# A change to a kernel

A Trainium2 kernel in raw Bass for eight cores. Each change is traced through the code before it is run; then its result is given, and at the end why.

## The reference

~~~python
import math
import jax, jax.numpy as jnp
from jax import lax
import numpy as np
D_MODEL = 1024
BATCH = 4
SEQ = 4096
DEPTH = 1
D_MIX = D_MODEL
W_A = D_MIX // 2
W_B = D_MIX - W_A
CHUNK = 128
HEADS_A = 8
DH_A = W_A // HEADS_A
SPATIAL_INIT_STD = 0.02
S5_GROUP = 16
S5_GROUPS = W_B // S5_GROUP
S5_STATE = 64
DT_MIN = 1e-3
DT_MAX = 1e-1
N_EXPERT_GROUPS = 4
EXPERTS_PER_GROUP = 8
TOP_K = 2
D_EXPERT = 256
PLE_DIM = 256
EPS = 1e-6
kernel_name = "hymba_gmlp_s5_hmoe_block"
def rmsnorm(x, g):
    xf = x.astype(jnp.float32)
    y = xf * lax.rsqrt(jnp.mean(xf * xf, axis=-1, keepdims=True) + EPS)
    return (y * g.astype(jnp.float32)).astype(x.dtype)
def gmlp_mixer(u, v, sgu_gain, w_s, b_s):
    bsz, seq, _ = u.shape
    u = jax.nn.gelu(u)
    v = rmsnorm(jax.nn.gelu(v), sgu_gain)
    v = v.reshape(bsz, seq // CHUNK, CHUNK, HEADS_A, DH_A)
    mask = jnp.tril(jnp.ones((CHUNK, CHUNK), dtype=v.dtype))
    z = jnp.einsum('hts,bcshd->bcthd', w_s * mask, v) + b_s.T[None, None, :, :, None]
    return u * z.reshape(bsz, seq, W_A)
def s5_mixer(s, a_re, a_im, log_dt, b_re, b_im, c_re, c_im, d_skip, w_glu, b_glu):
    dtype = s.dtype
    f32 = jnp.float32
    bsz, seq, _ = s.shape
    sf = s.astype(f32)
    lam = lax.complex(a_re.astype(f32), a_im.astype(f32))
    dt = jnp.exp(log_dt.astype(f32))[:, None]
    a_bar = jnp.exp(lam * dt)
    b_mat = lax.complex(b_re.astype(f32), b_im.astype(f32))
    b_bar = ((a_bar - 1.0) / lam)[..., None] * b_mat
    ug = sf.reshape(bsz, seq, S5_GROUPS, S5_GROUP).astype(jnp.complex64)
    bu = jnp.einsum('gpc,bsgc->bsgp', b_bar, ug)
    a_seq = jnp.broadcast_to(a_bar, bu.shape)
    def combine(left, right):
        a_l, b_l = left
        a_r, b_r = right
        return a_r * a_l, a_r * b_l + b_r
    _, states = lax.associative_scan(combine, (a_seq, bu), axis=1)
    c_mat = lax.complex(c_re.astype(f32), c_im.astype(f32))
    y = jnp.einsum('gcp,bsgp->bsgc', c_mat, states).real.reshape(bsz, seq, W_B)
    y = jax.nn.gelu(y + d_skip.astype(f32) * sf)
    gl = y @ w_glu.astype(f32) + b_glu.astype(f32)
    out = gl[..., :W_B] * jax.nn.sigmoid(gl[..., W_B:])
    return out.astype(dtype)
def hier_moe(xn, w_coarse, b_coarse, w_fine, b_fine, w_gate_e, w_up_e, w_down_e):
    bsz, seq, d = xn.shape
    n = bsz * seq
    xt = xn.reshape(n, d)
    xf = xt.astype(jnp.float32)
    pc = jax.nn.softmax(xf @ w_coarse.astype(jnp.float32) + b_coarse.astype(jnp.float32), axis=-1)
    g_sel = jnp.argmax(pc, axis=-1)
    p_g = jnp.max(pc, axis=-1)
    lf_all = jnp.einsum('nd,gde->nge', xf, w_fine.astype(jnp.float32)) + b_fine.astype(jnp.float32)
    lf = jnp.take_along_axis(lf_all, g_sel[:, None, None], axis=1)[:, 0]
    pf = jax.nn.softmax(lf, axis=-1)
    top_v, top_i = lax.top_k(pf, TOP_K)
    top_w = top_v / jnp.sum(top_v, axis=-1, keepdims=True) * p_g[:, None]
    comb_e = jnp.sum(jax.nn.one_hot(top_i, EXPERTS_PER_GROUP, dtype=jnp.float32) * top_w[..., None], axis=1)
    comb = (jax.nn.one_hot(g_sel, N_EXPERT_GROUPS, dtype=jnp.float32)[:, :, None] * comb_e[:, None, :]).astype(xt.dtype)
    y = jnp.zeros((n, d), dtype=xt.dtype)
    for g in range(N_EXPERT_GROUPS):
        h = jax.nn.silu(jnp.einsum('nd,edf->nef', xt, w_gate_e[g])) * jnp.einsum('nd,edf->nef', xt, w_up_e[g])
        y = y + jnp.einsum('nef,efd->nd', h * comb[:, g, :, None], w_down_e[g])
    return y.reshape(bsz, seq, d)
def setup_inputs(seed: int = 0) -> dict:
    key = jax.random.key(seed)
    ks = iter(jax.random.split(key, 40))
    L, D = DEPTH, D_MODEL
    G, P, C = S5_GROUPS, S5_STATE, S5_GROUP
    NG, EPG, F = N_EXPERT_GROUPS, EXPERTS_PER_GROUP, D_EXPERT
    nrm = lambda shape, std: jax.random.normal(next(ks), shape, jnp.float32) * std
    gain = lambda shape: 1.0 + nrm(shape, 0.02)
    n_idx = jnp.arange(P, dtype=jnp.float32)
    return {
        "x": nrm((BATCH, SEQ, D), 1.0),
        "p": nrm((L, BATCH, SEQ, PLE_DIM), 1.0),
        "norm1": gain((L, D)),
        "w_in": nrm((L, D, 2 * W_A + W_B), D ** -0.5),
        "sgu_norm": gain((L, W_A)),
        "w_spatial": nrm((L, HEADS_A, CHUNK, CHUNK), SPATIAL_INIT_STD),
        "b_spatial": gain((L, HEADS_A, CHUNK)),
        "a_re": -0.5 + nrm((L, G, P), 0.01),
        "a_im": math.pi * n_idx[None, None, :] + nrm((L, G, P), 0.01),
        "log_dt": jax.random.uniform(next(ks), (L, G), jnp.float32, math.log(DT_MIN), math.log(DT_MAX)),
        "b_re": nrm((L, G, P, C), (2 * C) ** -0.5),
        "b_im": nrm((L, G, P, C), (2 * C) ** -0.5),
        "c_re": nrm((L, G, C, P), (2 * P) ** -0.5),
        "c_im": nrm((L, G, C, P), (2 * P) ** -0.5),
        "d_skip": nrm((L, W_B), 1.0),
        "w_glu": nrm((L, W_B, 2 * W_B), W_B ** -0.5),
        "b_glu": nrm((L, 2 * W_B), 0.02),
        "out_norm_a": gain((L, W_A)),
        "out_norm_b": gain((L, W_B)),
        "w_out": nrm((L, D_MIX, D), D_MIX ** -0.5),
        "norm2": gain((L, D)),
        "w_coarse": nrm((L, D, NG), D ** -0.5),
        "b_coarse": nrm((L, NG), 0.01),
        "w_fine": nrm((L, NG, D, EPG), D ** -0.5),
        "b_fine": nrm((L, NG, EPG), 0.01),
        "w_gate_e": nrm((L, NG, EPG, D, F), D ** -0.5),
        "w_up_e": nrm((L, NG, EPG, D, F), D ** -0.5),
        "w_down_e": nrm((L, NG, EPG, F, D), F ** -0.5),
        "norm3": gain((L, D)),
        "w_ple_gate": nrm((L, D, D), D ** -0.5),
        "w_ple_proj": nrm((L, PLE_DIM, D), PLE_DIM ** -0.5),
        "final_norm": gain((D,)),
    }
def reference(x, p, norm1, w_in, sgu_norm, w_spatial, b_spatial, a_re, a_im, log_dt,
              b_re, b_im, c_re, c_im, d_skip, w_glu, b_glu, out_norm_a, out_norm_b,
              w_out, norm2, w_coarse, b_coarse, w_fine, b_fine, w_gate_e, w_up_e,
              w_down_e, norm3, w_ple_gate, w_ple_proj, final_norm):
    h = x
    for i in range(DEPTH):
        hn = rmsnorm(h, norm1[i])
        proj = hn @ w_in[i]
        u = proj[..., :W_A]
        v = proj[..., W_A:2 * W_A]
        s = proj[..., 2 * W_A:]
        o_a = gmlp_mixer(u, v, sgu_norm[i], w_spatial[i], b_spatial[i])
        o_b = s5_mixer(s, a_re[i], a_im[i], log_dt[i], b_re[i], b_im[i], c_re[i], c_im[i],
                       d_skip[i], w_glu[i], b_glu[i])
        mix = jnp.concatenate([rmsnorm(o_a, out_norm_a[i]), rmsnorm(o_b, out_norm_b[i])], axis=-1)
        h = h + mix @ w_out[i]
        h = h + hier_moe(rmsnorm(h, norm2[i]), w_coarse[i], b_coarse[i], w_fine[i], b_fine[i],
                         w_gate_e[i], w_up_e[i], w_down_e[i])
        gate = jax.nn.sigmoid(rmsnorm(h, norm3[i]) @ w_ple_gate[i])
        h = h + gate * (p[i] @ w_ple_proj[i])
    return rmsnorm(h, final_norm)
~~~

## The kernel

This version passes the check below. Parts that the changes do not touch are left out, as marked.

~~~python
import math
import numpy as np
import ml_dtypes
from contextlib import ExitStack
import concourse.bass as bass
import concourse.mybir as mybir
from concourse.bass_utils import run_bass_kernel_spmd
F32 = mybir.dt.float32
BF16 = mybir.dt.bfloat16
I32 = mybir.dt.int32
AF = mybir.ActivationFunctionType
ALU = mybir.AluOpType
SAME_ENG_WAIT = True
N_DMA_SEMS = 124
DMA_CLS = {"hw": (0, 12), "sw": (12, 8), "w0": (20, 8), "wl": (28, 8), "gat": (36, 4), "sct": (40, 4), "out": (44, 8), "xgat": (52, 2), "xsct": (54, 2), "xwl": (56, 2)}
for _e in range(32):
    DMA_CLS[f"xg{_e}"] = (60 + 2 * _e, 1)
    DMA_CLS[f"xs{_e}"] = (61 + 2 * _e, 1)
NO_HALO = False
NE = 32
NB = 10
NBB = 7
NCOL = 152
NTAIL = 24
BASE = 16512
TOP = 229344
WSZ = 128 * 6144
EPS = 1e-6
NTOK = 2048
GELU = AF.Gelu_apprx_tanh
def _is_psum_key(k):
    if isinstance(k, tuple):
        k = k[0]
    return isinstance(k, str) and k.startswith("ps")
# ... lines 35 to 37 left out
    def __init__(self, ap, keys):
        self.ap = ap
        self.keys = tuple(keys) if isinstance(keys, (list, tuple)) else (keys,)
    def __getitem__(self, idx):
        return V(self.ap[idx], self.keys)
    def rk(self, *keys):
        return V(self.ap, keys)
    def re(self, pattern, **kw):
        return V(self.ap.rearrange(pattern, **kw), self.keys)
    def bc(self, shape):
        return V(self.ap.broadcast_to(list(shape)), self.keys)
    def us(self, d):
        return V(self.ap.unsqueeze(d), self.keys)
class Mem:
    def __init__(self, lo, hi):
        self.cur = lo
        self.hi = hi
    def take(self, shape, dtype):
        n = 4 if dtype in (F32, I32) else 2
        for d in shape[1:]:
            n *= d
        off = self.cur
        self.cur = off + (n + 31) // 32 * 32
        assert self.cur <= self.hi, (shape, self.cur, self.hi)
        return off
class Prog:
# ... lines 64 to 66 left out
        self.es = ExitStack()
# ... lines 68 to 76 left out
        self.last = {}
        self.dmas_since_barrier = []
    def tile(self, shape, dtype, key=None, es=None):
        self.uid += 1
        name = f"t{self.uid}"
        t = self.nc.alloc_sbuf_tensor_at(name, list(shape), dtype, offset=(es or self.mem).take(shape, dtype))
        return V(t[:], key or name)
    def ptile(self, shape, dtype, key=None, es=None):
        self.uid += 1
        name = f"p{self.uid}"
        t = (es or self.es).enter_context(self.nc.psum_tensor(name, list(shape), dtype))
        return V(t[:], key or name)
    def _s(self, k):
        s = self.st.get(k)
        if s is None:
            s = self.st[k] = {"w": [], "r": [], "war": [], "pw": [], "pr": [], "blk": None}
        if self.blk != s["blk"]:
            if self.blk is not None:
                s["pw"] = list(set(s["pw"] + s["w"]))
                s["pr"] = list(set(s["pr"] + s["r"] + s["war"]))
            s["blk"] = self.blk
        return s
    def add(self, eng, fn, reads=(), writes=(), pwrites=(), is_dma=False, extra_deps=(), cls=None):
        op = Op()
        op.eng = eng
        op.fn = fn
        op.signal = False
        op.seq = 0
        op.is_dma = is_dma
        op.idx = len(self.ops)
        op.blk = self.blk
        deps = set(extra_deps)
        for k in reads:
            s = self._s(k)
            deps.update(s["w"])
            deps.update(s["pw"])
            if _is_psum_key(k):
                for r_ in s["r"] + s["pr"]:
                    if self.ops[r_].eng != eng:
                        deps.add(r_)
            s["r"].append(op.idx)
        for k in writes:
            s = self._s(k)
            for part in ("r", "w", "war", "pr", "pw"):
                deps.update(s[part])
            s["w"] = [op.idx]
            s["r"] = []
            s["war"] = []
            if self.blk is None:
                s["pr"] = []
                s["pw"] = []
        for k in pwrites:
            s = self._s(k)
            if s["r"] or (self.blk is None and s["pr"]):
                s["war"] = list(set(s["r"] + s["w"]))
                s["r"] = []
                s["w"] = []
                if self.blk is None:
                    s["war"] = list(set(s["war"] + s["pr"] + s["pw"]))
                    s["pr"] = []
                    s["pw"] = []
            deps.update(s["pr"])
            deps.update(s["pw"])
            deps.update(s["war"])
            s["w"].append(op.idx)
        deps.discard(op.idx)
        if is_dma:
            cls = cls or ("sw" if eng == "pool" else "hw")
            base, cnt = DMA_CLS[cls]
            k = self.cls_n.get(cls, 0)
            self.cls_n[cls] = k + 1
            op.slot = base + k % cnt
            self.dma_uses[op.slot] += 1
            op.target = 16 * self.dma_uses[op.slot]
            if cls != "w0":
                self.dmas_since_barrier.append(op.idx)
        elif fn is not None:
            self.last[eng] = op.idx
        op.deps = deps
        self.ops.append(op)
        return op
    def barrier(self):
        deps = set(self.last.values()) | set(self.dmas_since_barrier)
        self.dmas_since_barrier = []
        for e in ("pe", "act", "dve", "pool", "sp"):
            self.add(e, None, extra_deps=deps)
        self.st = {k: v for k, v in self.st.items() if k in self.keep}
    def emit(self, final_wait_keys=()):
# ... lines 165 to 167 left out
        def skip_same(dop, op):
            return dop.eng == op.eng and (not op.is_dma) and (dop.eng == "pe" or not SAME_ENG_WAIT)
# ... lines 170 to 181 left out
        sems = {e: self.es.enter_context(nc.semaphore(f"sem_{e}")) for e in engs}
        dsem = [self.es.enter_context(nc.semaphore(f"dsem{i}")) for i in range(N_DMA_SEMS)]
        streams = {e: [op for op in ops if op.eng == e] for e in engs}
        def run(eng_name, eng):
            waited = {}
            def one(op):
# ... lines 188 to 205 left out
                for key, val in need.items():
                    if waited.get(key, 0) >= val:
                        continue
                    waited[key] = val
# ... lines 210 to 222 left out
            def note(op):
                nonlocal done_seq
                if op.is_dma:
                    done_dma[op.slot] = op.target
                elif op.signal:
                    done_seq = op.seq
# ... lines 229 to 261 left out
        with nc.Block() as block:
            @block.tensor
            def _(e):
                run("pe", e)
            @block.scalar
            def _(e):
                run("act", e)
            @block.vector
            def _(e):
                run("dve", e)
            @block.gpsimd
            def _(e):
                for most in (NTOK - 1, 2 * NTOK - 1):
                    self.bounds[most] = e.alloc_register(f"bound{most}")
                    e.reg_mov(self.bounds[most], most)
                run("pool", e)
            @block.sync
            def _(e):
                run("sp", e)
        self.es.close()
    def _rw(self, out, ins, pw):
        reads = []
        for x in ins:
            if isinstance(x, V):
                reads.extend(x.keys)
        if pw:
            return dict(reads=reads, pwrites=list(out.keys))
        return dict(reads=reads, writes=list(out.keys))
    @staticmethod
    def _a(x):
        return x.ap if isinstance(x, V) else x
    def tt(self, out, a, b, op, eng="dve", pw=False):
        self.add(eng, lambda e: e.tensor_tensor(out=out.ap, in0=a.ap, in1=b.ap, op=op), **self._rw(out, (a, b), pw))
    def ts(self, out, a, s1, op0, s2=None, op1=None, eng="dve", pw=False):
        kw = {}
        if op1 is not None:
            kw["op1"] = op1
        self.add(eng, lambda e: e.tensor_scalar(out=out.ap, in0=a.ap, scalar1=self._a(s1), scalar2=self._a(s2), op0=op0, **kw),
                 **self._rw(out, (a, s1, s2), pw))
    def stt(self, out, a, s, b, op0, op1, pw=False):
        self.add("dve", lambda e: e.scalar_tensor_tensor(out=out.ap, in0=a.ap, scalar=self._a(s), in1=b.ap, op0=op0, op1=op1),
                 **self._rw(out, (a, s, b), pw))
    def actf(self, out, a, func, scale=None, bias=None, accum=None, pw=False):
        kw = {}
        if scale is not None:
            kw["scale"] = self._a(scale)
        if bias is not None:
            kw["bias"] = self._a(bias)
        rw = self._rw(out, (a, scale, bias), pw)
        if accum is not None:
            kw["accum_out"] = accum.ap
            rw.setdefault("writes", [])
            rw["writes"] = list(rw["writes"]) + list(accum.keys)
        self.add("act", lambda e: e.activation(out=out.ap, in_=a.ap, func=func, **kw), **rw)
    def cp(self, out, a, eng="dve", pw=False):
        if eng == "act":
            self.add("act", lambda e: e.copy(out=out.ap, in_=a.ap), **self._rw(out, (a,), pw))
        else:
            self.add(eng, lambda e: e.tensor_copy(out=out.ap, in_=a.ap), **self._rw(out, (a,), pw))
    def mm(self, out, lhsT, rhs, start, stop):
        self.add("pe", lambda e: e.matmul(out.ap, lhsT=lhsT.ap, rhs=rhs.ap, start=start, stop=stop),
                 reads=list(lhsT.keys) + list(rhs.keys), pwrites=list(out.keys))
    def tr(self, out, a, ident):
        self.add("pe", lambda e: e.transpose(out=out.ap, in_=a.ap, identity=ident.ap),
                 reads=list(a.keys) + list(ident.keys), pwrites=list(out.keys))
    def scan(self, out, d0, d1, init):
        self.add("dve", lambda e: e.tensor_tensor_scan(out=out.ap, data0=d0.ap, data1=d1.ap, initial=self._a(init),
                                                        op0=ALU.mult, op1=ALU.add),
                 **self._rw(out, (d0, d1, init), True))
    def recip(self, out, a):
        self.add("dve", lambda e: e.reciprocal(out=out.ap, in_=a.ap), **self._rw(out, (a,), False))
    def dma(self, out, a, q="sp", pw=False, cls=None, **kw):
        oap = self._a(out)
        iap = self._a(a)
        rd = list(a.keys) if isinstance(a, V) else []
        wk = list(out.keys) if isinstance(out, V) else ["OUT"]
        which = dict(pwrites=wk) if (pw or not isinstance(out, V)) else dict(writes=wk)
        self.add(q, lambda e: e.dma_start(out=oap, in_=iap, **kw), reads=rd, is_dma=True, cls=cls, **which)
    def gather(self, out, table, idx, most, cls="gat"):
        self.add("pool", lambda e: e.indirect_dma_start(out=out.ap, out_offset=None, in_=table.ap,
                                                        in_offset=bass.IndirectOffsetOnAxis(ap=idx.ap, axis=0),
                                                        bounds_check=self.bounds[most], oob_is_err=False),
                 reads=list(table.keys) + list(idx.keys), writes=list(out.keys), is_dma=True, cls=cls)
    def scatter(self, table, idx, a, most, cls="sct"):
        self.add("pool", lambda e: e.indirect_dma_start(out=table.ap, out_offset=bass.IndirectOffsetOnAxis(ap=idx.ap, axis=0),
                                                        in_=a.ap, in_offset=None, bounds_check=self.bounds[most], oob_is_err=False),
                 reads=list(a.keys) + list(idx.keys), pwrites=list(table.keys), is_dma=True, cls=cls)
def pipeline(nt, stages, t0=0):
    ns = len(stages)
    for step in range(nt - t0 + ns - 1):
        for s_ in reversed(range(ns)):
            t = t0 + step - s_
            if t0 <= t < nt:
                stages[s_](t)
def build_program(nc):
    P = Prog(nc)
    I = {}
    def din(name, shape, dt=F32):
        I[name] = nc.dram_tensor(name, list(shape), dt, kind="ExternalInput").ap()
    din("x", [NTOK, 1024]); din("xprev", [NTOK, 1024]); din("p", [NTOK, 256])
    din("w_in", [1024, 1536]); din("w_glu", [512, 1024]); din("w_out", [1024, 1024])
    din("w_pg", [1024, 1024]); din("w_pp", [256, 1024])
    din("wall", [NE * WSZ])
    din("wr", [1024, 36]); din("br", [1, 36])
    din("gvec", [6, 1024])
    din("bsp", [128, 512]); din("wsT", [8, 128, 128]); din("maskS", [128, 128]); din("gT", [128, 8])
# ... lines 368 to 371 left out
    out_d = nc.dram_tensor("out", [NTOK, 1024], F32, kind="ExternalOutput").ap()
    xnd = V(nc.dram_tensor("xnd", [NTOK, 1024], BF16, kind="Internal").ap(), "xnd")
    hd = nc.dram_tensor("hd", [NTOK, 1024], F32, kind="Internal").ap()
    yd = V(nc.dram_tensor("yd", [2 * NTOK, 1024], F32, kind="Internal").ap(), "yd")
    P.mem = Mem(BASE, TOP)
    ident = P.tile([128, 128], F32, "ident")
    identb = P.tile([128, 128], BF16, "identb")
    P.dma(ident, I["ident"])
    P.cp(identb, ident)
    gbc = P.tile([128, 1024], F32, "gbc")
    mixTb = P.tile([128, 4, NTOK], BF16, "mixTb", es=Mem(TOP - 16384, TOP))
    HLO = P.mem.cur + 32
    es_t = Mem(HLO, TOP)
    wts = P.tile([128, 2, 16], F32, "wts", es=es_t)
    gidx = P.tile([128, NCOL], I32, "gidx", es=es_t)
    sidx = P.tile([128, NCOL], I32, "sidx", es=es_t)
    fl = P.tile([1, 32], I32, "fl", es=es_t)
    tfl = P.tile([1, 1], I32, "tfl", es=es_t)
    tend = P.tile([128, 32], F32, "tend", es=es_t)
    pcol = P.tile([128, 1], F32, "pcol", es=es_t)
    tsrc = P.tile([1, 32], I32, "tsrc", es=es_t)
    for e_ in range(NE):
        P.flags[("x", e_)] = fl[:, e_:e_ + 1]
    P.flags["tail"] = tfl
    HEND = es_t.cur
    def load_gain(row, n=1024, col0=0):
        P.dma(gbc[:, 0:n], I["gvec"][row:row + 1, col0:col0 + n].partition_broadcast(128).rearrange("p a n -> p (a n)"))
    nhalf = P.tile([128, 1], F32, "nhalf")
    P.add("dve", lambda e: e.memset(nhalf.ap, -0.5), writes=["nhalf"])
    def rstd_from_ss(ss, n, tmp, out):
        P.ts(tmp, ss, 1.0 / n, ALU.mult, s2=EPS, op1=ALU.add, eng="pool")
        P.tt(out, tmp, nhalf, ALU.pow, eng="pool")
    def norm_tm(src, dst_bf, scratch, ss, tmp, rstd, lo_bf=None, xf=None):
        P.actf(scratch, src, AF.Square, accum=ss)
        rstd_from_ss(ss, 1024, tmp, rstd)
        if lo_bf is None:
            P.stt(dst_bf, src, rstd, gbc, ALU.mult, ALU.mult)
        else:
            P.stt(xf, src, rstd, gbc, ALU.mult, ALU.mult)
            P.cp(dst_bf, xf, eng="act")
            P.tt(lo_bf, xf, dst_bf, ALU.subtract)
    es_a = Mem(HLO, TOP - 16384)
    sm = lambda shape, key=None, dt=F32: P.tile(shape, dt, key, es=es_a)
    NSEG = 64
    NCH = 128
    rho = P.tile([128, 16], F32, "rho", es=es_a)
    Rr = P.tile([128, 16, NSEG], F32, "Rr", es=es_a); Ri = P.tile([128, 16, NSEG], F32, "Ri", es=es_a)
    QTp = P.tile([128, 32, 2, 128], BF16, "QTp", es=es_a)
    MT = P.tile([128, 32, 128], BF16, "MT", es=es_a)
    PT = P.tile([128, 16, 2, 128], BF16, "PT", es=es_a)
    Wins = P.tile([128, 8, 512], BF16, "Wins", es=es_a)
    P.dma(Wins, I["w_in"][:, 1024:1536].rearrange("(c p) f -> p c f", p=128), q="pool")
    gT1 = P.tile([128, 8], F32, "gT1", es=es_a); P.dma(gT1, I["gT"])
    es_s = Mem(es_a.cur, es_a.hi)
    sm = lambda shape, key=None, dt=F32: P.tile(shape, dt, key, es=es_s)
# ... lines 427 to 434 left out
    def view(t, shape):
        n = 1
        for d in shape[1:]:
            n *= d
        v = t[:, 0:n]
        if len(shape) == 3:
            return v.re("p (a b) -> p a b", a=shape[1])
        if len(shape) == 4:
            return v.re("p (a b c) -> p a b c", a=shape[1], b=shape[2])
        return v
    def newt(shape=(128, 16)):
        return sm(list(shape))
    def cmul(orr, oi, ar, ai, br_, bi_, shape):
        t1, t2, t3, t4 = [view(t, shape) for t in ctmp]
        P.tt(t1, ar, br_, ALU.mult); P.tt(t2, ai, bi_, ALU.mult)
        P.tt(t3, ar, bi_, ALU.mult); P.tt(t4, ai, br_, ALU.mult)
        P.tt(orr, t1, t2, ALU.subtract, pw=True); P.tt(oi, t3, t4, ALU.add, pw=True)
    MAGIC = 12582912.0
# ... lines 453 to 464 left out
    for bit in (16, 8, 4, 2, 1):
        bsel = newt(); P.ts(bsel, mneg, float(1 - bit), ALU.add, s2=0.0, op1=ALU.max)
        bb = newt(); P.ts(bb, bsel, 1.0, ALU.min)
        m2_ = newt(); P.stt(m2_, bb, -float(bit), mneg, ALU.mult, ALU.add); mneg = m2_
# ... lines 469 to 475 left out
    def horner(coefs, u):
        acc = newt(); P.ts(acc, u, coefs[-1], ALU.mult)
        for c in reversed(coefs[1:-1]):
            nxt = newt(); P.stt(nxt, acc, c, u, ALU.add, ALU.mult); acc = nxt
        return acc
# ... lines 481 to 570 left out
    Wglu = P.tile([128, 4, 1024], BF16, "Wglu", es=es_a)
    P.dma(Wglu, I["w_glu"].rearrange("(c p) f -> p c f", p=128), q="pool")
    bglu_bc = P.tile([128, 1024], F32, "bglu_bc", es=es_a)
# ... lines 574 to 578 left out
    xT_blk = P.tile([128, 8, 1024], BF16, "xTblk", es=es_a)
    Zb2 = [P.tile([128, 32, 8, 16], BF16, f"Zb{i}", es=es_a) for i in range(2)]
    Ub2 = [P.tile([128, 32, 128], BF16, f"Ub{i}", es=es_a) for i in range(2)]
    T1 = P.tile([128, 8, NSEG], F32, "T1", es=es_a); T2 = P.tile([128, 8, NSEG], F32, "T2", es=es_a)
    TA = P.tile([128, 8, NSEG], F32, "TA", es=es_a); TB = P.tile([128, 8, NSEG], F32, "TB", es=es_a)
    Xr2 = [P.tile([128, 16, NCH + 1], BF16, f"Xr{i}", es=es_a) for i in range(2)]
    Xi2 = [P.tile([128, 16, NCH + 1], BF16, f"Xi{i}", es=es_a) for i in range(2)]
    xin_r = P.tile([128, 16], F32, "xin_r", es=es_a); xin_i = P.tile([128, 16], F32, "xin_i", es=es_a)
    P.add("dve", lambda e: e.memset(xin_r.ap, 0.0), writes=["xin_r"])
    P.add("dve", lambda e: e.memset(xin_i.ap, 0.0), writes=["xin_i"])
    ds2 = [P.tile([128, 8, 8, 16], BF16, f"ds_bf{i}", es=es_a) for i in range(2)]
    ypre2 = [P.tile([128, 8, 128], F32, f"ypre{i}", es=es_a) for i in range(2)]
    y_bf = P.tile([128, 8, 512], BF16, "y_bf", es=es_a)
    obn = y_bf
    xst = [P.tile([128, 1024], F32, f"xst{i}", es=es_a) for i in range(2)]
    xnb = [P.tile([128, 1024], BF16, f"xnb{i}", es=es_a) for i in range(4)]
    sq_scr = P.tile([128, 1024], BF16, "sq_scr", es=es_a)
    gas = [P.tile([128, 512], F32, f"ga{i}", es=es_a) for i in range(3)]
    gss = [P.tile([128, 512], F32, f"gs{i}", es=es_a) for i in range(3)]
    sst3 = [P.tile([128, 1], F32, f"ssg{i}", es=es_a) for i in range(3)]
    stmp3 = [P.tile([128, 1], F32, f"stg{i}", es=es_a) for i in range(3)]
    srs3 = [P.tile([128, 1], F32, f"srg{i}", es=es_a) for i in range(3)]
    sst = [P.tile([128, 1], F32, f"ss{i}", es=es_a) for i in range(2)]
    stmp = [P.tile([128, 1], F32, f"stmp{i}", es=es_a) for i in range(2)]
    srs = [P.tile([128, 1], F32, f"srs{i}", es=es_a) for i in range(2)]
    cr1 = P.tile([128, 8], F32, "cr1", es=es_a); cr2 = P.tile([128, 8], F32, "cr2", es=es_a)
# ... lines 605 to 610 left out
    def psN_q(q):
        return psN[:, q, :].rk(("psN", q // 2))
    def psN_bank(b_):
        return psN[:, 2 * b_:2 * b_ + 2, :].re("p a b -> p (a b)").rk(("psN", b_))
# ... lines 615 to 617 left out
        t0 = (blk % 2) * 1024
# ... lines 619 to 651 left out
    def A_level1(blk, halves=(0, 1)):
# ... lines 653 to 655 left out
        for hf in halves:
# ... lines 657 to 665 left out
            for seg in range(NCH // NSEG):
# ... lines 667 to 679 left out
                L = NSEG - 1
# ... lines 681 to 690 left out
    def A_out(blk, part):
        t0 = (blk % 2) * 1024
        zb = Zb2[blk % 2]; ub = Ub2[blk % 2]
        Xr = Xr2[blk % 2]; Xi = Xi2[blk % 2]
        yT = ub.re("p (ct j) c -> p ct j c", ct=4)
        if part == 0:
            for ct in range(4):
                def pY(hh, ct=ct):
                    return psZ[hh] if ct % 2 == 0 else (psAf if hh == 0 else psBf)[:, 0:512]
                ds_ = ds2[ct % 2]; yp_ = ypre2[ct % 2]
                for gl in range(8):
# ... lines 702 to 706 left out
                    P.mm(o, ub[:, g, :], MT[:, g, :], False, True)
                P.tt(ds_, zb[:, ct * 8:(ct + 1) * 8], dsk_bc[:, ct * 128:(ct + 1) * 128].re("p (g c) -> p g c", g=8).us(2).bc((128, 8, 8, 16)), ALU.mult, eng="pool")
                ypv = yp_.re("p j (g c) -> p g j c", g=8)
                for hh in range(2):
# ... lines 711 to 719 left out
        def pglu(j, hh):
            return (psZ[hh] if j % 2 == 0 else (psA if hh == 0 else psB)[:, 0, :])
        def g_s0(j):
            for hh in range(2):
                for ct in range(4):
                    P.mm(pglu(j, hh), yT[:, ct, j, :], Wglu[:, ct, hh * 512:(hh + 1) * 512], ct == 0, ct == 3)
        def g_s1(j):
            P.tt(gas[j % 3], pglu(j, 0), bglu_bc[:, 0:512], ALU.add)
            P.tt(gss[j % 3], pglu(j, 1), bglu_bc[:, 512:1024], ALU.add)
            P.actf(gss[j % 3], gss[j % 3], AF.Sigmoid)
        def g_s2(j):
            P.tt(gas[j % 3], gas[j % 3], gss[j % 3], ALU.mult)
            P.actf(sq_scr[:, 0:512], gas[j % 3], AF.Square, accum=sst3[j % 3])
            rstd_from_ss(sst3[j % 3], 512, stmp3[j % 3], srs3[j % 3])
        def g_s3(j):
            P.stt(obn[:, j, :], gas[j % 3], srs3[j % 3], gob_bc, ALU.mult, ALU.mult, pw=True)
        pipeline(8, [g_s0, g_s1, g_s2, g_s3])
        for ct in range(4):
            pq = psN_bank(ct % 2)
            for j in range(8):
                P.tr(pq[:, j * 128:(j + 1) * 128], obn[:, j, ct * 128:(ct + 1) * 128], identb)
            dst = mixTb[:, ct, t0:t0 + 1024].re("p (c j) -> p j c", j=8)
            P.cp(dst, pq.re("p (j c) -> p j c", j=8), eng="act", pw=True)
    if not NO_HALO:
        A_front(0)
        A_front(1)
        A_level1(0)
    A_front(2)
    if not NO_HALO:
        A_level1(1)
    A_front(3)
# ... lines 751 to 754 left out
    A_out(2, 1)
    A_out(3, 0)
    A_out(3, 1)
    P.barrier()
    es_ps.close()
    load_gain(0)
    es_b = Mem(HEND + NBB * 12288, TOP - 16384)
    Winuv = P.tile([128, 8, 1024], BF16, "Winuv", es=es_b)
    Winu = Winuv[:, :, 0:512].rk("Winu"); Winv = Winuv[:, :, 512:1024].rk("Winv")
    P.dma(Winu, I["w_in"][:, 0:512].rearrange("(c p) f -> p c f", p=128), q="pool")
    P.dma(Winv, I["w_in"][:, 512:1024].rearrange("(c p) f -> p c f", p=128), q="pool")
    Wout = P.tile([128, 8, 1024], BF16, "Wout", es=es_b)
    P.dma(Wout, I["w_out"].rearrange("(c p) f -> p c f", p=128), q="pool")
    wring = P.tile([128, NB * 6144], BF16, "wring", es=Mem(HEND, TOP))
    P.keep = {("W", k) for k in range(NB)}
    def wload(e_):
        k = e_ % NB
        P.dma(wring[:, k * 6144:(k + 1) * 6144].rk(("W", k)), I["wall"][e_ * WSZ:(e_ + 1) * WSZ].rearrange("(p n) -> p n", p=128),
              q="pool", cls="w0", max_dma_last_dim=8192)
    bsp = P.tile([128, 512], F32, "bsp", es=es_b); P.dma(bsp, I["bsp"])
    sgu_bc = P.tile([128, 512], F32, "sgu_bc", es=es_b)
    P.dma(sgu_bc, I["gvec"][5:6, 0:512].partition_broadcast(128).rearrange("p a n -> p (a n)"))
    goa_bc = P.tile([128, 512], F32, "goa_bc", es=es_b)
    P.dma(goa_bc, I["gvec"][4:5, 0:512].partition_broadcast(128).rearrange("p a n -> p (a n)"))
    wsTf = P.tile([128, 8, 128], F32, "wsTf", es=es_b)
    P.dma(wsTf, I["wsT"].rearrange("h s t -> s h t"))
    maskS = P.tile([128, 128], F32, "maskS", es=es_b); P.dma(maskS, I["maskS"])
    wsTb = P.tile([128, 8, 128], BF16, "wsTb", es=es_b)
    P.tt(wsTb, wsTf, maskS.us(1).bc((128, 8, 128)), ALU.mult)
    def ring(n, shape, dt, name):
        return [P.tile(shape, dt, f"{name}{i}", es=es_b) for i in range(n)]
# ... lines 786 to 791 left out
    sqb = P.tile([128, 1024], BF16, "sqb", es=es_b)
    NS = 3
# ... lines 794 to 803 left out
    def rstd3(j, t, n):
        rstd_from_ss(ssb[j][t % NS], n, stb[j][t % NS], srb[j][t % NS])
    def hdr(t):
        return V(hd[t * 128:(t + 1) * 128, :], ("hd", t))
    def b_s0(t):
        P.dma(xsb[t % 2], I["x"][t * 128:(t + 1) * 128, :])
        P.actf(sqb, xsb[t % 2], AF.Square, accum=ssb[0][t % NS])
        rstd3(0, t, 1024)
    def b_s1(t):
        P.stt(xnbt[t % 2], xsb[t % 2], srb[0][t % NS], gbc, ALU.mult, ALU.mult)
        for dc in range(8):
            P.tr(psTt[:, dc, :], xnbt[t % 2][:, dc * 128:(dc + 1) * 128], identb)
    def b_s1b(t):
        P.cp(xnTt[t % 2], psTt, eng="dve")
    def b_s2(t):
        for dc in range(8):
            P.mm(psU[t % 2], xnTt[t % 2][:, dc, :], Winu[:, dc, :], dc == 0, dc == 7)
        for dc in range(8):
            P.mm(psV, xnTt[t % 2][:, dc, :], Winv[:, dc, :], dc == 0, dc == 7)
    def b_s3(t):
        P.actf(vg[t % 2], psV, GELU)
        P.actf(ug[t % 3], psU[t % 2], GELU)
        P.actf(sqb[:, 0:512], vg[t % 2], AF.Square, accum=ssb[1][t % NS])
        rstd3(1, t, 512)
    def b_s4(t):
        P.stt(vbf[t % 2], vg[t % 2], srb[1][t % NS], sgu_bc, ALU.mult, ALU.mult)
        for hh in range(8):
            P.mm(psZ[:, hh * 64:(hh + 1) * 64], wsTb[:, hh, :], vbf[t % 2][:, hh * 64:(hh + 1) * 64], True, True)
    def b_s5(t):
        P.tt(oa[t % 2], psZ, bsp, ALU.add)
        P.tt(oa[t % 2], oa[t % 2], ug[t % 3], ALU.mult)
        P.actf(sqb[:, 0:512], oa[t % 2], AF.Square, accum=ssb[2][t % NS])
        rstd3(2, t, 512)
    def b_s6(t):
        P.stt(oan[t % 2], oa[t % 2], srb[2][t % NS], goa_bc, ALU.mult, ALU.mult)
        for ct in range(4):
            P.tr(psX[:, ct, :], oan[t % 2][:, ct * 128:(ct + 1) * 128], identb)
    def b_s6b(t):
        P.cp(mTa[t % 2], psX[:, 0:4, :], eng="act")
        P.dma(xsb2[t % 2], I["x"][t * 128:(t + 1) * 128, :])
    def b_s7(t):
        cols = slice(t * 128, (t + 1) * 128)
        for hh in range(2):
            o = psD[:, hh * 512:(hh + 1) * 512]
            for kk in range(8):
                lhs = mTa[t % 2][:, kk, :] if kk < 4 else mixTb[:, kk - 4, cols]
                P.mm(o, lhs, Wout[:, kk, hh * 512:(hh + 1) * 512], kk == 0, kk == 7)
        P.tt(hst[t % 2], xsb2[t % 2], psD, ALU.add)
        P.dma(hdr(t), hst[t % 2])
        if t % 2 == 0 and t // 2 < NBB:
            wload(t // 2)
    pipeline(16, [b_s0, b_s1, b_s1b, b_s2, b_s3, b_s4, b_s5, b_s6, b_s6b, b_s7])
    P.barrier()
    es_ps.close()
    RLO = HEND + NB * 12288
    es_m = Mem(RLO, TOP)
    ring = wring
    for e_ in range(NBB, NB):
        wload(e_)
    load_gain(1)
    es_n = Mem(RLO, TOP)
    br_bc = P.tile([128, 36], F32, "br_bc", es=es_n)
    P.dma(br_bc, I["br"].partition_broadcast(128).rearrange("p a n -> p (a n)"))
    cst = P.tile([128, 384], F32, "cst", es=es_n)
    P.dma(cst, I["cst"])
    logit = P.tile([128, 16, 36], F32, "logit", es=es_n)
    es_r = Mem(es_n.cur, TOP)
    wrf = P.tile([128, 8, 36], F32, "wrf", es=es_n)
    P.dma(wrf, I["wr"].rearrange("(c p) f -> p c f", p=128))
    wrh = P.tile([128, 8, 36], BF16, "wrh", es=es_n); wrl = P.tile([128, 8, 36], BF16, "wrl", es=es_n)
    P.cp(wrh, wrf); P.tt(wrl, wrf, wrh, ALU.subtract)
    def ringn(n, shape, dt, name):
        return [P.tile(shape, dt, f"{name}{i}", es=es_n) for i in range(n)]
    xfs = ringn(3, [128, 1024], F32, "xf")
    sq2 = P.tile([128, 1024], BF16, "sq2", es=es_n)
# ... lines 879 to 885 left out
    psLG = [P.ptile([128, 512], F32, f"psLG{i}", es=es_ps) for i in range(2)]
    hin = ringn(4, [128, 1024], F32, "hin")
    def hk2(t):
        return hin[t % 4]
    def n_sg(t):
        P.dma(hin[t % 4], hdr(t))
    def n_s0(t):
        P.actf(sq2, hk2(t), AF.Square, accum=ss2[t % 3])
        rstd_from_ss(ss2[t % 3], 1024, st2[t % 3], sr2[t % 3])
    def n_s1(t):
        P.stt(xfs[t % 3], hk2(t), sr2[t % 3], gbc, ALU.mult, ALU.mult)
        P.cp(xhi[t % 3], xfs[t % 3], eng="act")
        P.dma(V(xnd.ap[t * 128:(t + 1) * 128, :], "xnd"), xhi[t % 3], pw=True)
        P.tt(xlo[t % 2], xfs[t % 3], xhi[t % 3], ALU.subtract)
    def n_s2(t):
        for dc in range(8):
            P.tr(psH[t % 2][:, dc, :], xhi[t % 3][:, dc * 128:(dc + 1) * 128], identb)
        for dc in range(8):
            P.tr(psLo[t % 2][:, dc, :], xlo[t % 2][:, dc * 128:(dc + 1) * 128], identb)
    def n_s2b(t):
        P.cp(hiTt[t % 2], psH[t % 2], eng="act")
        P.cp(loTt[t % 2], psLo[t % 2], eng="dve")
    def n_s3(t):
        terms = []
        for dc in range(8):
            terms += [(hiTt[t % 2][:, dc, :], wrh[:, dc, :]), (hiTt[t % 2][:, dc, :], wrl[:, dc, :]), (loTt[t % 2][:, dc, :], wrh[:, dc, :])]
        for n_, (l_, r_) in enumerate(terms):
            P.mm(psLG[t % 2][:, 0:36], l_, r_, n_ == 0, n_ == len(terms) - 1)
        P.tt(logit[:, t, :], psLG[t % 2][:, 0:36], br_bc, ALU.add, pw=True)
    pipeline(16, [n_sg, lambda t: None, n_s0, n_s1, n_s2, n_s2b, n_s3])
    P.barrier()
    es_ps.close()
    rt = lambda shape, dt=F32: P.tile(shape, dt, None, es=es_r)
    AXX = mybir.AxisListType.X
    def reduce_x(out, in_, op):
        P.add("dve", lambda e: e.tensor_reduce(out=out.ap, in_=in_.ap, axis=AXX, op=op),
              reads=list(in_.keys), writes=list(out.keys))
# ... lines 923 to 926 left out
    onesb = rt([128, 128], BF16)
    P.add("pool", lambda e: e.memset(onesb.ap, 1.0), writes=list(onesb.keys))
    ones32 = rt([128, 32])
    P.add("pool", lambda e: e.memset(ones32.ap, 1.0), writes=list(ones32.keys))
    S4 = (128, 16, 4); S8 = (128, 16, 8)
    def onehot_max(src, desc, shape, mx):
        reduce_x(mx, src, ALU.max)
        ge = rt(list(shape)); P.tt(ge, src, mx.us(2).bc(shape), ALU.is_ge)
        P.tt(ge, ge, desc.us(1).bc(shape), ALU.mult)
        mk = rt([128, 16]); reduce_x(mk, ge, ALU.max)
        oh = rt(list(shape)); P.tt(oh, desc.us(1).bc(shape), mk.us(2).bc(shape), ALU.is_equal)
        return oh
# ... lines 939 to 945 left out
    SGE = (128, 16, 4, 8)
# ... lines 947 to 973 left out
    HB = 63.5 / 128
    na = rt([128, 32]); P.ts(na, psNe[:, 0:32], 1.0 / 128, ALU.mult, s2=HB, op1=ALU.add)
    nb = rt([128, 32]); P.ts(nb, na, MAGIC2, ALU.add)
    tnum = rt([128, 32]); P.ts(tnum, nb, -MAGIC2 - 4.0, ALU.add, s2=0.0, op1=ALU.max)
    P.scan(tend, ones32, tnum, 0.0)
    tb = rt([128, 32]); P.tt(tb, tend, tnum, ALU.subtract)
    P.stt(tb, tb, 128.0, e256, ALU.mult, ALU.subtract)
    adj = rt([128, 32]); P.ts(adj, tb, 7680.0, ALU.add)
    P.ts(fl, psNe[0:1, 0:32], -256.0, ALU.add, s2=0.0, op1=ALU.max)
    P.cp(tfl, tend[0:1, 31:32])
    S32 = (128, 16, 32)
# ... lines 985 to 999 left out
    RH = [rt([128, 8, NCOL]) for _ in range(2)]
# ... lines 1001 to 1012 left out
    P.cp(sidx, row, eng="act")
# ... lines 1014 to 1017 left out
    def ringm(n, shape, dt, name):
        return [P.tile(shape, dt, f"{name}{i}", es=es_m) for i in range(n)]
    NXG = 3
    stg = ringm(3, [128, 2048], F32, "stg")
    xg = ringm(NXG, [128, 2, 1024], BF16, "xg")
    xgT = ringm(2, [128, 8, 256], BF16, "xgT")
    gsb = ringm(2, [128, 512], BF16, "gsb")
    heT = ringm(2, [128, 2, 256], BF16, "heT")
    ysb = ringm(4, [128, 1024], F32, "ysb")
    xgX = ringm(1, [128, 2, 1024], BF16, "xgX")[0]
    xgTX = ringm(1, [128, 8, 256], BF16, "xgTX")[0]
    heTX = ringm(1, [128, 2, 256], BF16, "heTX")[0]
    es_ps = ExitStack()
    psXg = [P.ptile([128, 8, 128], BF16, f"psXg{i}", es=es_ps) for i in range(2)]
# ... lines 1032 to 1034 left out
    for t_ in xg + [xgX]:
        P.add("pool", lambda e, t_=t_: e.memset(t_.ap, 0.0), writes=[(t_.keys[0], 0), (t_.keys[0], 1)])
    yn = [0]
    def half(t_, c):
        return t_[:, c, :].rk((t_.keys[0], c))
    def c_t(src, dst, nc_):
        for c in range(nc_):
            for dc in range(8):
                P.tr(psXg[c][:, dc, :], half(src, c)[:, dc * 128:(dc + 1) * 128], identb)
            P.cp(dst[:, :, c * 128:(c + 1) * 128], psXg[c], pw=True)
    def c_u(k, xT_, dst, b, n=256):
        for a, ps in ((0, psG[b]), (1, psU[b])):
            for ft in range(2):
                for dc in range(8):
                    c0 = k * 6144 + a * 2048 + dc * 256 + ft * 128
                    P.mm(ps[:, ft, 0:n], ring[:, c0:c0 + 128].rk(("W", k)), xT_[:, dc, 0:n], dc == 0, dc == 7)
        g_ = gsb[b].re("p (a n) -> p a n", a=2)[:, :, 0:n]
        P.actf(g_, psG[b][:, :, 0:n], AF.Silu)
        P.tt(dst[:, :, 0:n], g_, psU[b][:, :, 0:n], ALU.mult)
    def c_d(k, hT_, c, col, scls):
        w = ring[:, k * 6144 + 4096:(k + 1) * 6144].rk(("W", k))
        y_ = ysb[yn[0] % 4]
        yn[0] += 1
        for hh in range(2):
            for ft in range(2):
                c0 = ft * 1024 + hh * 512
                P.mm(psY[hh], hT_[:, ft, c * 128:(c + 1) * 128], w[:, c0:c0 + 512], ft == 0, ft == 1)
            P.cp(y_[:, hh * 512:(hh + 1) * 512], psY[hh], eng=("dve" if hh == 0 else "act"), pw=True)
        P.scatter(yd, sidx[:, col:col + 1], y_, 2 * NTOK - 1, cls=scls)
    def extra(cols, blk, k, gcls, scls):
        P.blk = blk
        n_ = len(cols)
        for c in range(n_):
            P.gather(half(xgX, c), xnd, gidx[:, cols[c]:cols[c] + 1], NTOK - 1, cls=gcls)
        c_t(xgX, xgTX, n_)
        c_u(k, xgTX, heTX, 0, 128 * n_)
        for c in range(n_):
            c_d(k, heTX, c, cols[c], scls)
        P.blk = None
    Wpg = ring[:, 12288:20480].re("p (c f) -> p c f", c=8).rk("Wpg")
    Wpp = ring[:, 20480:22528].re("p (c f) -> p c f", c=2).rk("Wpp")
    pieces = [(e_, j) for e_ in range(NB, NE) for j in range(3)]
    when = {}
    for e_ in range(NB, NE):
        when.setdefault(max(e_ - NB, (e_ - NB + 1) * (NE - 3) // (NE - NB)), []).append(e_)
    nst = [0]
    def stage_piece():
        n = nst[0]
        if n >= len(pieces):
            return
        nst[0] += 1
        e_, j = pieces[n]
        src = I["wall"][e_ * WSZ:(e_ + 1) * WSZ].rearrange("(p n) -> p n", p=128)[:, j * 2048:(j + 1) * 2048]
        P.dma(stg[n % 3], src, cls="wl")
    def cast_expert(e_):
        k = e_ % NB
        for j in range(3):
            n = (e_ - NB) * 3 + j
            st = stg[n % 3]
            c0 = k * 6144 + j * 2048
            for q in range(2):
                on_dve = (j == 0) or (j == 2 and q == 0)
                P.cp(ring[:, c0 + q * 1024:c0 + (q + 1) * 1024].rk(("W", k)), st[:, q * 1024:(q + 1) * 1024], eng=("dve" if on_dve else "act"), pw=True)
            stage_piece()
    for _ in range(3):
        stage_piece()
    def m_w(e_):
        for c in range(2):
            P.gather(half(xg[e_ % NXG], c), xnd, gidx[:, 2 * e_ + c:2 * e_ + c + 1], NTOK - 1)
    def m_t(e_):
        c_t(xg[e_ % NXG], xgT[e_ % 2], 2)
    def m_u(e_):
        c_u(e_ % NB, xgT[e_ % 2], heT[e_ % 2], e_ % 2)
    def m_d(e_):
        for c in range(2):
            c_d(e_ % NB, heT[e_ % 2], c, 2 * e_ + c, "sct")
        extra([64 + 2 * e_, 65 + 2 * e_], ("x", e_), e_ % NB, f"xg{e_}", f"xs{e_}")
        for f_ in when.get(e_, []):
            cast_expert(f_)
        if e_ == 24:
            P.dma(Wpg.rk("Wpg", ("W", 2), ("W", 3)), I["w_pg"].rearrange("(c p) f -> p c f", p=128), q="pool")
            P.dma(Wpp.rk("Wpp", ("W", 3)), I["w_pp"].rearrange("(c p) f -> p c f", p=128), q="pool")
    nop = lambda i: None
    assert NE % NB == 2
    pipeline(NE, [m_w, nop, m_t, m_u, m_d])
    P.blk = "tail"
    tcol = P.tile([128, 1], F32, "tcol", es=es_m)
    tcolb = P.tile([128, 1], BF16, "tcolb", es=es_m)
    tcm = P.tile([128, 32], F32, "tcm", es=es_m)
    P.ts(tcm, tend, pcol, ALU.is_le)
    P.add("dve", lambda e: e.tensor_reduce(out=tcol.ap, in_=tcm.ap, axis=mybir.AxisListType.X, op=ALU.add),
          reads=list(tcm.keys), writes=list(tcol.keys))
    P.ts(tcolb, tcol, float(NE - 1), ALU.min)
    P.mm(psY[0][0:1, 0:32], tcolb, identb[:, 0:32], True, True)
    P.ts(tsrc, psY[0][0:1, 0:32], float(WSZ), ALU.mult)
    def tload(i):
        k = i % 2
        def fn(e):
            with e.register(f"tl{i}") as r:
                e.reg_load(r, tsrc.ap[0:1, i:i + 1])
                v = bass.RuntimeValue.of_register_unchecked(r, min_val=0, max_val=(NE - 1) * WSZ)
                ins = e.dma_start(out=ring.ap[:, k * 6144:(k + 1) * 6144], in_=I["wall"][bass.ds(v, WSZ)].rearrange("(p n) -> p n", p=128),
                                  max_dma_last_dim=8192)
                got = e.get_value_cache().lookup(v * 4)
                if got is not None:
                    e.free_register(got.val)
            return ins
        P.add("pool", fn, reads=list(tsrc.keys), writes=[("W", k)], is_dma=True, cls="xwl")
    for i in range(NTAIL):
        tload(i)
        extra([128 + i], "tail", i % 2, "xgat", "xsct")
        P.blk = "tail"
    P.blk = None
    P.keep = set()
# ... lines 1149 to 1151 left out
    NH = 9
    load_gain(2)
    gbc2 = P.tile([128, 1024], F32, "gbc2", es=es_3)
    P.dma(gbc2, I["gvec"][3:4, :].partition_broadcast(128).rearrange("p a n -> p (a n)"))
    def ring3(n, shape, dt, name):
        return [P.tile(shape, dt, f"{name}{i}", es=es_3) for i in range(n)]
# ... lines 1158 to 1161 left out
    sq3 = P.tile([128, 1024], BF16, "sq3", es=es_3)
# ... lines 1163 to 1171 left out
    def hk_(t):
        return hrow[t % NH]
    ygs = [ring3(2, [128, 1024], F32, f"yg{k}_") for k in range(2)]
    def c_sg(t):
        P.dma(pst[t % 3], I["p"][t * 128:(t + 1) * 128, :])
        P.dma(hk_(t), hdr(t))
        for k in range(2):
            P.dma(ygs[k][t % 2], V(yd.ap[k * NTOK + t * 128:k * NTOK + (t + 1) * 128, :], "yd"))
    def c_s0(t):
        for k in range(2):
            P.stt(hk_(t), ygs[k][t % 2], wts[:, k, t:t + 1], hk_(t), ALU.mult, ALU.add)
        P.actf(sq3, hk_(t), AF.Square, accum=ss3[0][t % NS3])
        rstd_from_ss(ss3[0][t % NS3], 1024, st3[0][t % NS3], sr3[0][t % NS3])
    def c_s1(t):
        P.stt(xh3[t % 2], hk_(t), sr3[0][t % NS3], gbc, ALU.mult, ALU.mult)
        P.cp(pbf[t % 2], pst[t % 3], eng="act")
        for dc in range(8):
            P.tr(psT3[t % 2][:, dc, :], xh3[t % 2][:, dc * 128:(dc + 1) * 128], identb)
        for kk in range(2):
            P.tr(pslot(t)[:, kk, :], pbf[t % 2][:, kk * 128:(kk + 1) * 128], identb)
    def pslot(t):
        b = 2 * (t % 2)
        return psP3[:, b:b + 2, :]
    def c_s1b(t):
        P.cp(x3T[t % 2], psT3[t % 2], eng="act")
        P.cp(pTt[t % 2], pslot(t), eng="act")
    def c_s2(t):
        for hh in range(2):
            hs = slice(hh * 512, (hh + 1) * 512)
            g_ = psGt[(2 * t + hh) % 3]
            for dc in range(8):
                P.mm(g_, x3T[t % 2][:, dc, :], Wpg[:, dc, hs], dc == 0, dc == 7)
            for kk in range(2):
                P.mm(psPp[hh], pTt[t % 2][:, kk, :], Wpp[:, kk, hs], kk == 0, kk == 1)
            P.actf(gts[t % 2][:, hs].rk(("gts", t % 2, hh)), g_, AF.Sigmoid)
            P.tt(gts[t % 2][:, hs].rk(("gts", t % 2, hh)), gts[t % 2][:, hs].rk(("gts", t % 2, hh)), psPp[hh], ALU.mult)
    def c_s3(t):
        P.tt(hk_(t), hk_(t), gts[t % 2].rk(("gts", t % 2, 0), ("gts", t % 2, 1)), ALU.add, eng="pool")
    def c_s4(t):
        P.actf(sq3, hk_(t), AF.Square, accum=ss3[1][t % NS3])
        rstd_from_ss(ss3[1][t % NS3], 1024, st3[1][t % NS3], sr3[1][t % NS3])
    def c_s5(t):
        P.stt(ost[t % 2], hk_(t), sr3[1][t % NS3], gbc2, ALU.mult, ALU.mult)
        P.dma(out_d[t * 128:(t + 1) * 128, :], ost[t % 2])
# ... lines 1216 to 1218 left out
    P.emit(final_wait_keys=["OUT"])
# ... lines 1220 to 1237 left out
def _pg(a):
    return np.ascontiguousarray(a.reshape(16, 2, 64).transpose(1, 2, 0).reshape(128, 16))
def _pgc(a):
    return np.ascontiguousarray(a.reshape(16, 2, 64, 16).transpose(1, 2, 0, 3).reshape(128, 256))
# ... lines 1242 to 1276 left out
def run(inputs, cores=8):
    nc = bass.Bass("TRN2", target_bir_lowering=False)
    build_program(nc)
    in_maps = make_in_maps(inputs)[:cores]
    res = run_bass_kernel_spmd(nc, in_maps, core_ids=list(range(cores)))
    return res.results
def kernel(**inputs):
    results = run(inputs)
    out = np.zeros((4, 4096, 1024), np.float32)
    for c in range(8):
        b, half = c // 2, c % 2
        out[b, half * NTOK:(half + 1) * NTOK] = results[c]["out"]
    return out
~~~

## The check

Each version is built for the chip and then run in the instruction-level simulator with its race detector on. The run must end, and the outputs must be finite and agree with the reference within bounds. A version can fail by a data race, a semaphore race, a deadlock, NaN or inf, wrong values, a read of memory that it has not written, or a refusal by the build. The simulator fills memory that was never written with NaN and refuses most reads of bytes that still belong to an earlier tile. The race detector takes semaphore waits and drains, with what follows from them, as order. Queue order serves between TensorE's matmuls and transposes, except in the row-tile case below; on another engine it does not order a compute instruction's write after an earlier compute instruction's read, whatever the distance. It also counts as data races, when nothing orders them, two engines on one PSUM bank and 32-partition quadrant, reads included; two matmuls from different row tiles of one tiling mode into one bank and quadrant; and two Pool instructions in which different Q7 cores both read or both write the same 16 partitions, the cores being counted from each operand's start partition. A wait on an engine's compute instruction covers its earlier compute instructions. Most reads of SBUF or PSUM bytes last written under another tensor's name are refused, padding included.

## Change 1, to the kernel above

~~~diff
--- before.py
+++ after.py
@@ -346,13 +346,15 @@
         self.add("pool", lambda e: e.indirect_dma_start(out=table.ap, out_offset=bass.IndirectOffsetOnAxis(ap=idx.ap, axis=0),
                                                         in_=a.ap, in_offset=None, bounds_check=self.bounds[most], oob_is_err=False),
                  reads=list(a.keys) + list(idx.keys), pwrites=list(table.keys), is_dma=True, cls=cls)
-def pipeline(nt, stages, t0=0):
+def pipeline(nt, stages, t0=0, last=None):
     ns = len(stages)
     for step in range(nt - t0 + ns - 1):
         for s_ in reversed(range(ns)):
             t = t0 + step - s_
             if t0 <= t < nt:
                 stages[s_](t)
+        if last is not None and step >= t0 + ns - 1:
+            last(step - ns + 1)
 def build_program(nc):
     P = Prog(nc)
     I = {}
@@ -393,6 +395,7 @@
     for e_ in range(NE):
         P.flags[("x", e_)] = fl[:, e_:e_ + 1]
     P.flags["tail"] = tfl
+    wrf = P.tile([128, 8, 36], F32, "wrf", es=es_t)
     HEND = es_t.cur
     def load_gain(row, n=1024, col0=0):
         P.dma(gbc[:, 0:n], I["gvec"][row:row + 1, col0:col0 + n].partition_broadcast(128).rearrange("p a n -> p (a n)"))
@@ -758,6 +761,7 @@
     P.barrier()
     es_ps.close()
     load_gain(0)
+    P.dma(wrf, I["wr"].rearrange("(c p) f -> p c f", p=128))
     es_b = Mem(HEND + NBB * 12288, TOP - 16384)
     Winuv = P.tile([128, 8, 1024], BF16, "Winuv", es=es_b)
     Winu = Winuv[:, :, 0:512].rk("Winu"); Winv = Winuv[:, :, 512:1024].rk("Winv")
@@ -770,7 +774,7 @@
     def wload(e_):
         k = e_ % NB
         P.dma(wring[:, k * 6144:(k + 1) * 6144].rk(("W", k)), I["wall"][e_ * WSZ:(e_ + 1) * WSZ].rearrange("(p n) -> p n", p=128),
-              q="pool", cls="w0", max_dma_last_dim=8192)
+              q="pool", cls="w0", max_dma_last_dim=1024)
     bsp = P.tile([128, 512], F32, "bsp", es=es_b); P.dma(bsp, I["bsp"])
     sgu_bc = P.tile([128, 512], F32, "sgu_bc", es=es_b)
     P.dma(sgu_bc, I["gvec"][5:6, 0:512].partition_broadcast(128).rearrange("p a n -> p (a n)"))
@@ -858,8 +862,6 @@
     RLO = HEND + NB * 12288
     es_m = Mem(RLO, TOP)
     ring = wring
-    for e_ in range(NBB, NB):
-        wload(e_)
     load_gain(1)
     es_n = Mem(RLO, TOP)
     br_bc = P.tile([128, 36], F32, "br_bc", es=es_n)
@@ -868,8 +870,6 @@
     P.dma(cst, I["cst"])
     logit = P.tile([128, 16, 36], F32, "logit", es=es_n)
     es_r = Mem(es_n.cur, TOP)
-    wrf = P.tile([128, 8, 36], F32, "wrf", es=es_n)
-    P.dma(wrf, I["wr"].rearrange("(c p) f -> p c f", p=128))
     wrh = P.tile([128, 8, 36], BF16, "wrh", es=es_n); wrl = P.tile([128, 8, 36], BF16, "wrl", es=es_n)
     P.cp(wrh, wrf); P.tt(wrl, wrf, wrh, ALU.subtract)
     def ringn(n, shape, dt, name):
@@ -889,6 +889,8 @@
         return hin[t % 4]
     def n_sg(t):
         P.dma(hin[t % 4], hdr(t))
+        if t % 4 == 2 and NBB + t // 4 < NB:
+            wload(NBB + t // 4)
     def n_s0(t):
         P.actf(sq2, hk2(t), AF.Square, accum=ss2[t % 3])
         rstd_from_ss(ss2[t % 3], 1024, st2[t % 3], sr2[t % 3])
@@ -1042,12 +1044,13 @@
             for dc in range(8):
                 P.tr(psXg[c][:, dc, :], half(src, c)[:, dc * 128:(dc + 1) * 128], identb)
             P.cp(dst[:, :, c * 128:(c + 1) * 128], psXg[c], pw=True)
-    def c_u(k, xT_, dst, b, n=256):
+    def c_u(k, xT_, b, n=256):
         for a, ps in ((0, psG[b]), (1, psU[b])):
             for ft in range(2):
                 for dc in range(8):
                     c0 = k * 6144 + a * 2048 + dc * 256 + ft * 128
                     P.mm(ps[:, ft, 0:n], ring[:, c0:c0 + 128].rk(("W", k)), xT_[:, dc, 0:n], dc == 0, dc == 7)
+    def c_g(dst, b, n=256):
         g_ = gsb[b].re("p (a n) -> p a n", a=2)[:, :, 0:n]
         P.actf(g_, psG[b][:, :, 0:n], AF.Silu)
         P.tt(dst[:, :, 0:n], g_, psU[b][:, :, 0:n], ALU.mult)
@@ -1067,7 +1070,8 @@
         for c in range(n_):
             P.gather(half(xgX, c), xnd, gidx[:, cols[c]:cols[c] + 1], NTOK - 1, cls=gcls)
         c_t(xgX, xgTX, n_)
-        c_u(k, xgTX, heTX, 0, 128 * n_)
+        c_u(k, xgTX, k % 2, 128 * n_)
+        c_g(heTX, k % 2, 128 * n_)
         for c in range(n_):
             c_d(k, heTX, c, cols[c], scls)
         P.blk = None
@@ -1076,7 +1080,7 @@
     pieces = [(e_, j) for e_ in range(NB, NE) for j in range(3)]
     when = {}
     for e_ in range(NB, NE):
-        when.setdefault(max(e_ - NB, (e_ - NB + 1) * (NE - 3) // (NE - NB)), []).append(e_)
+        when.setdefault(max(e_ - NB, (e_ - NB + 1) * (NE - 5) // (NE - NB)), []).append(e_)
     nst = [0]
     def stage_piece():
         n = nst[0]
@@ -1104,19 +1108,22 @@
     def m_t(e_):
         c_t(xg[e_ % NXG], xgT[e_ % 2], 2)
     def m_u(e_):
-        c_u(e_ % NB, xgT[e_ % 2], heT[e_ % 2], e_ % 2)
+        c_u(e_ % NB, xgT[e_ % 2], e_ % 2)
+    def m_g(e_):
+        c_g(heT[e_ % 2], e_ % 2)
     def m_d(e_):
         for c in range(2):
             c_d(e_ % NB, heT[e_ % 2], c, 2 * e_ + c, "sct")
         extra([64 + 2 * e_, 65 + 2 * e_], ("x", e_), e_ % NB, f"xg{e_}", f"xs{e_}")
-        for f_ in when.get(e_, []):
-            cast_expert(f_)
         if e_ == 24:
             P.dma(Wpg.rk("Wpg", ("W", 2), ("W", 3)), I["w_pg"].rearrange("(c p) f -> p c f", p=128), q="pool")
             P.dma(Wpp.rk("Wpp", ("W", 3)), I["w_pp"].rearrange("(c p) f -> p c f", p=128), q="pool")
+    def m_c(e_):
+        for f_ in when.get(e_, []):
+            cast_expert(f_)
     nop = lambda i: None
     assert NE % NB == 2
-    pipeline(NE, [m_w, nop, m_t, m_u, m_d])
+    pipeline(NE, [m_w, nop, m_t, m_u, m_g, m_d], last=m_c)
     P.blk = "tail"
     tcol = P.tile([128, 1], F32, "tcol", es=es_m)
     tcolb = P.tile([128, 1], BF16, "tcolb", es=es_m)
~~~

### Trace

1. Hunks in order.
 - `pipeline` gains `last`, called at the end of a step with `step - ns + 1`.
 - `wrf` (8·36·4 = 1152 bytes per partition) moves from `es_n` to `es_t`, so `HEND` rises.
 - The `wrf` DMA moves to the start of the second phase, on `sp`.
 - `wload` uses `max_dma_last_dim=1024`.
 - The loads of slots 7 to 9 move into `n_sg`.
 - `c_u` is split into `c_u` (matmuls) and `c_g` (Silu, multiply). `extra` uses PSUM set `k % 2` instead of 0.
 - `when` uses `NE - 5`. `m_g` becomes its own stage, and casts move from `m_d` into `m_c`.

2. `HEND` in bytes. `BASE` 16512 + 512 + 256 + 4096 = 21376, so `HLO` = 21408. Then `wts` 128, `gidx` 608, `sidx` 608, `fl` 128, `tfl` 32, `tend` 128, `pcol` 32 and `tsrc` 128 give 23200, and `wrf` gives 24352. `nhalf` takes 21376 to 21408, below `HLO`.

3. Does `es_b` still fit? It runs from 24352 + 86016 = 110368 to 212960, so 102592 bytes. Printed tiles: `Winuv` 16384, `Wout` 16384, three 2048 vectors, `wsTf` 4096, `maskS` 512, `wsTb` 2048, `sqb` 2048, which sum to 47616. The ring declarations are left out. From their uses, with every doubtful one taken as F32: `xsb`, `xsb2`, `hst` 24576; `xnbt`, `xnTt` 8192; `vg` 4096; `ug` 6144; `vbf` 2048; `oa` 4096; `oan` 2048; `mTa` 2048, which sum to 53248. The 27 small columns add 864. The estimate is 101728, leaving 864 bytes. It fits on that estimate, though the exact declarations are unseen.

4. `es_m` starts at 24352 + 122880 = 147232, with 82112 bytes. Its use is 24576 + 12288 + 8192 + 2048 + 2048 + 16384 + 4096 + 4096 + 1024, plus 192 for the tail tiles, or 74944. That fits. `es_n` loses and gains 1152. `es_r` begins 1152 later; its total cannot be formed.

5. Could `wrf` be overwritten or read early? Its bytes lie inside `es_a`, but the DMA follows `P.barrier()`, which makes `sp` wait on `self.last` and every DMA since the previous barrier. In phase B `wring` starts at `HEND`, just above `wrf`. The next barrier drops the key "wrf", but the DMA is class "hw", so it sits in `dmas_since_barrier` and every engine waits for it before `P.cp(wrh, wrf)`. All 288 columns are written under the name of that tile. This closes.

6. Slots 7 to 9: `t % 4 == 2 and NBB + t // 4 < NB` gives t = 2, 6, 10 → 7, 8, 9; t = 14 gives 10 and is refused by the test. All three are loaded once. Their bytes belonged to `es_b` tiles, whose last users precede the barrier that Pool has waited on. `es_n` starts at `RLO`, above slot 9. `P.keep` holds `("W", k)` over the following barrier, so the matmuls of experts 7 to 9 still depend on these DMAs. Experts 8 and 9 reuse w0 semaphore slots 0 and 1, as the order of loads always made them; the wait for reuse is in the omitted part of `emit`. The loads are now later, which only spaces the uses further.

7. Smaller DMA runs: 6144 elements become 6 runs of 1024 if the unit is elements, 128·6 = 768 descriptors, 48 data pairs per engine. The `Wpg` DMA on the same queue has 128·8 = 1024 runs. The partition dim stays first with 128 rows. The cast from F32 to BF16 stays on Pool, which the Trainium skill's DMA page requires. No fault is found.

8. `pipeline` with six stages: step s issues m_d(s-5), m_g(s-4), m_u(s-3), m_t(s-2), the empty stage, m_w(s), then m_c(s-5) from s = 5. The last step is 36: m_d(31), m_c(31). Other callers pass no `last`.

9. Can `extra` overwrite live PSUM? `psG[e%2]` is filled by m_u(e) at step e+3 and read by m_g(e) at step e+4. In step e+4, m_d(e-1) runs first, and its `extra` uses (e-1)%10%2 = (e-1)%2, the other set. That set was consumed by m_g(e-1) at step e+3 and is refilled by m_u(e+1) later in step e+4. Example: step 9 has extra(4) on set 0, m_g(5) reading set 1, then m_u(6) on set 0. Had set 0 stayed fixed, extra at odd e-1 would have destroyed it; `k % 2` prevents that. The wrap from 9 to 0 keeps parity because NB = 10 is even.

10. Are those uses ordered? On entering a block `_s` adds `w`, `r` and `war` to `pw` and `pr`; matmul `pwrites` depend on them. On returning with `blk` None, a nonempty `s["r"]` makes `war` take `r`, `w`, `pr` and `pw`. So m_u(6) waits for both extra(4)'s and m_g(4)'s ACT and DVE reads. The handling of skipped blocks is in omitted lines; such edges from a block to later main matmuls are expressed by the same sets. Two ft groups share a bank, but ft 0 ends before ft 1 starts, so its cleared bits are no longer needed (the Trainium skill's PSUM page says data survives the clear).

11. Other buffers: `heT[e%2]` is written at e+4, read by m_d(e) at e+5, rewritten at e+6. `xgT[e%2]` is written at e+2, read at e+3, rewritten at e+4. `xg` keeps its three slots and distance. `gsb` is written and consumed within one `c_g`, with its key tracked.

12. Casts: expert f must come after m_d(f-10) and before m_u(f). `max(f-10, (f-9)*27//22)` gives f=10→1, f=20→13, f=31→27. m_c(27) ends step 32 and m_u(31) is in step 34. For f=10: step 6 against 13; f=20: step 18 against 23. With `NE - 3`, f=31 would give 29, the end of step 34, after m_u(31) had been issued; the new constant removes this. Pieces are still consumed in order through three `stg` slots.

13. At `e_ == 24`, `Wpg` and `Wpp` take slots 2 and 3. Experts 22 and 23 finished m_d and extra in earlier steps, and no cast targets these slots afterwards. The tail uses slots 0 and 1, with set `i % 2`, after m_g(31). Every dependency points to an earlier issued operation, so the printed order shows no cycle.

14. Weighing: no fault was found. The riskiest access is `extra` writing PSUM while a main expert's result waits for `m_g`; `c_u(k, xgTX, k % 2, 128 * n_)` closes it. The remaining doubt is the tight `es_b` space and the omitted `emit`. The forecast is a pass.

Verdict before the run: it passes the check (chance of passing: 86 in 100).

### Result

The version passed the check. It also gave the right result on a Trainium2 chip.

## Why change 1 passed

A near version gave wrong values:

~~~text
output 0 (4, 4096, 1024): relative error 2.572e-02 (under 2e-2 is asked for); farthest at (1, 2846, 385): 0.46366041898727417 for -0.6842072010040283
~~~

From that version to this one:

~~~diff
--- before.py
+++ after.py
@@ -1081,5 +1081,5 @@
     when = {}
     for e_ in range(NB, NE):
-        when.setdefault(max(e_ - NB, (e_ - NB + 1) * (NE - 3) // (NE - NB)), []).append(e_)
+        when.setdefault(max(e_ - NB, (e_ - NB + 1) * (NE - 5) // (NE - NB)), []).append(e_)
     nst = [0]
     def stage_piece():
~~~

The place most easily broken is the time of the cast of expert 31. `m_c(w)` is issued at the end of step w+5, and `m_u(f)` in step f+3, so a cast is in time only if w is at most f-3. With `(NE - 5)` expert 31 gets 22·27//22 = 27: it is cast at the end of step 32, before `m_u(31)` in step 34. The other late experts also fit: 30 gets 25 and 29 gets 24.

The near version has `(NE - 3)`, which gives 29 for expert 31, the end of step 34, after `m_u(31)` was issued in that step. Its gate and up matmuls therefore read slot 1 as expert 21 left it, while `m_d(31)` in step 36 takes the down weights of expert 31. By the same formula experts 28 to 30 land exactly at f-3, so only 31 is late.

The tracker orders the cast after those reads, so this is finite wrong data, not a race, as the 2.572e-02 error shows; that the farthest element belongs to expert 31 is likely, not run. In the kernel before the change, five stages put the casts of `m_d(29)` in step 33, ahead of `m_u(31)`. The deciding rule, that a dependency follows only writes already issued, comes from `add`.

The trace in hindsight. The forecast was right. Step 12 decided it: it computed `f=31→27` and showed that with `NE - 3` the cast comes at the end of step 34, after `m_u(31)`, which is the near version's fault. Step 14 names the PSUM reuse by `extra` as the riskiest access; the near run points instead to the cast of step 12.

Step 3 rested on left-out ring declarations, with 864 bytes left on its estimate, and steps 6 and 10 leaned on the unseen `emit`. Step 7 guessed the unit of `max_dma_last_dim`. The pass settles that the space fits and that the left-out lines order these accesses in the runs made; it does not give the exact space left or confirm the unit.

To carry over. When a software pipeline gains a stage and its refill moves to the end of the step, recompute for every slot the step of the refill and of the first read, above all for the last items; issue-order tracking keeps a late refill free of races but not right.
